# A change to a kernel

A Trainium2 kernel in raw Bass. Each change is traced through the code before it is run; then its result is given, and at the end why.

## The inputs

From the reference program:

~~~python
D_MODEL = 1024
BATCH = 1
SEQ = 512
DEPTH = 2
DEC_BATCH = 8
DEC_SEQ = 4
PAST_LEN = 1024
PAGE_SIZE = 128
N_ATTN_LAYERS = (DEPTH + 1) // 2
N_CONV_LAYERS = DEPTH // 2
A_WIDTH = D_MODEL // 2
HD_A = 64
H_A = A_WIDTH // (2 * HD_A)
DK_A = 2 * HD_A
DV_A = 2 * HD_A
B_WIDTH = D_MODEL - A_WIDTH
CONV_B_WIDTH = 31
C_WIDTH = D_MODEL
CONV_C_WIDTH = 3
IN_EVEN = 3 * A_WIDTH + 2 * B_WIDTH
N_GROUPS = 4
EXPERTS_PER_GROUP = 8
N_EXPERTS = N_GROUPS * EXPERTS_PER_GROUP
TOP_K_IN_GROUP = 2
F_EXPERT = 512
MOE_BLOCK = 128
Q_BLOCK = 128
ALIBI_MAX = 8.0
EPS = 1e-6
NEG_BIG = -1e30
kernel_name = 'hybrid_diffattn_conformer_shortconv_hmoe_step'
~~~

The reference program's inputs, by name, type and shape:

~~~text
x_prompt: float32 [1, 512, 1024]
x_sample: float32 [8, 4, 1024]
cache_k: float32 [1, 80, 128, 4, 128]
cache_v: float32 [1, 80, 128, 4, 128]
state_conv_b: float32 [1, 8, 30, 512]
state_conv_c: float32 [1, 8, 2, 1024]
page_table: int32 [8, 8]
c_prompt: float32 [1, 1024]
c_sample: float32 [8, 1024]
norm_mix_g: float32 [2, 1024]
norm_ffn_g: float32 [2, 1024]
w_ada: float32 [2, 1024, 6144]
b_ada: float32 [2, 6144]
w_in_a: float32 [1, 1024, 2560]
q_norm_g: float32 [1, 2, 64]
k_norm_g: float32 [1, 2, 64]
lam_q1: float32 [1, 64]
lam_k1: float32 [1, 64]
lam_q2: float32 [1, 64]
lam_k2: float32 [1, 64]
subln_g: float32 [1, 128]
convb_w: float32 [1, 31, 1, 512]
convb_b: float32 [1, 512]
convb_ln_g: float32 [1, 512]
convb_ln_b: float32 [1, 512]
w_out_a: float32 [1, 1024, 1024]
w_in_c: float32 [1, 1024, 3072]
convc_w: float32 [1, 3, 1, 1024]
w_out_c: float32 [1, 1024, 1024]
w_group: float32 [2, 1024, 4]
b_group: float32 [2, 4]
w_router: float32 [2, 1024, 32]
b_router: float32 [2, 32]
w_gate_up: float32 [2, 32, 1024, 1024]
w_down: float32 [2, 32, 512, 1024]
~~~

## The kernel

This version passes the check below. Parts that the changes do not touch are left out, as marked.

~~~python
from contextlib import ExitStack
import numpy as np
import concourse.bass as bass
from concourse import mybir
F32 = mybir.dt.float32
I32 = mybir.dt.int32
ALU = mybir.AluOpType
ACT = mybir.ActivationFunctionType
AX = mybir.AxisListType.X
P = 128
D = 1024
KD = D // P
TP, NSEQ, TS = 512, 8, 4
NS = NSEQ * TS
T = TP + NS
NT = TP // P + 1
LS = NT - 1
H, HD = 4, 64
# ... lines 19 to 22 left out
E, G, EG = 32, 4, 8
FE = 512
CAP = 64
XC = 32
NB = 1 + 16
assert CAP + XC * (NB - 1) >= T
PAIRS = E // 2
XTRA = 2 * (2 * T // XC)
XR = -(-(E * CAP + (XTRA + NB - 1) * XC) // P) * P
BIG = 1e30
EPS = 1e-6
LAM_INIT = 0.2
NR = E + G
MODS = 6
SLOT = 4096
NSLOT = 6
C_ID, C_ONE, C_UP, C_I32, C_I32M, C_GRPM, C_I32N, C_ROW, C_FAR, C_PASS, C_EPS, C_SUM, NC = (
# ... lines 40 to 77 left out
    to = np.arange(64)
    own = (to // 16 == b[:, None]) & (to // 4 % 4 == h[:, None]) & (to % 4 == t[:, None])
    return np.concatenate([past] + new + [own & (m[:, None] == k) for k in range(2)], 1).astype(np.float32)
W_PRM, W_C, W_LAM = 0, 512, 1536
W_U, W_US, W_CV, W_V, W_RAW, W_SG = 0, 2168, 3256, 5432, 7992, 9528
W_N = W_SG + T
W_PT, W_E = W_RAW, W_CV
W_QB, W_S, W_KT, W_PS, W_OS, W_CM = 1216, 2240, 3296, 7992, 8568, 9592
W_RN = W_US
# ... lines 87 to 89 left out
    2048, 2232, 2392, 2712, 2872, 3064, 3224, 3384, 3544, 3864, 4376)
assert R_TH + E * (NB - 1) <= R_EX
# ... lines 92 to 97 stand in the diff
def hybrid_step(nc, a, o):
    with ExitStack() as ctx:
        def sb(name, shape, dt=F32):
            return ctx.enter_context(nc.sbuf_tensor(name, shape, dt))
        def sem(name):
            return ctx.enter_context(nc.semaphore(name))
        ring = sb("ring", [P, NSLOT, SLOT])
        X = sb("X", [P, NT, D])
        Hb = sb("Hb", [P, NT, D])
        hT = sb("hT", [P, KD, T])
        W = sb("W", [P, W_N])
        C = sb("C", [P, NC])
        modT = sb("modT", [P, 2 * MODS * KD, 9])
# ... lines 111 to 115 left out
        lamw = sb("lamw", [P, 8])
        cT = sb("cT", [P, KD, 32])
# ... lines 118 to 123 left out
        ps = ctx.enter_context(nc.psum_tensor("ps", [P, 8, 512], F32))
        x_dram = nc.dram_tensor("x_rows", (XR, D), F32).ap()
        ident, ones, upper = C[:, C_ID:C_ID + P], C[:, C_ONE:C_ONE + P], C[:, C_UP:C_UP + P]
        epsc = C[:, C_EPS:C_EPS + 1]
        bT = prm[:, 0:96]
# ... lines 129 to 132 left out
        neglam = lamw[:, 4:5]
        def w(at, *dims, rows=P):
            v = W[0:rows, at:at + int(np.prod(dims))]
            if len(dims) == 1:
                return v
            n = "abcd"[:len(dims)]
            return v.rearrange(f"p ({' '.join(n)}) -> p {' '.join(n)}", **dict(zip(n, dims)))
        def bank(b, *dims, rows=P, at=0):
            v = ps[0:rows, b, at:at + int(np.prod(dims))]
            if len(dims) == 1:
                return v
            n = "abcd"[:len(dims)]
            return v.rearrange(f"p ({' '.join(n)}) -> p {' '.join(n)}", **dict(zip(n, dims)))
        uT, uS = w(W_U, 4, PAD + TP), w(W_US, 4, NSEQ, PAD + TS)
        cv, V, raw, sg = w(W_CV, 4, T), w(W_V, NT, 512), w(W_RAW, 3, 512), w(W_SG, T)
# ... lines 148 to 150 left out
        sq = hflat[:, 2 * H * T:2 * H * T + 512]
# ... lines 152 to 157 left out
        tflat = hT[:, :, :].rearrange("p c t -> p (c t)")
# ... lines 159 to 166 left out
        def store_rows(eng, at, y, done_sem, parts=2):
            r, n = P // parts, D // parts
            for z in range(parts):
                eng.dma_start(x_dram[at, n * z:n * z + n], y[r * z:r * z + r, :]).then_inc(done_sem, 16)
        def rows(i):
            return P if i < LS else NS
        def toks(i):
            return slice(P * i, P * i + rows(i))
        def mod(l, m):
# ... lines 176 to 185 stand in the diff
            "sp_q sp_kt sp_eva sp_evd sp_s sp_new sp_d sp_exp sp_pt sp_ptev sp_ov sp_oev sp_ot sp_h "
            "on_sq on_mm on_root on_ok ln_mm ln_x ln_sq ln_root ln_n out_dma "
            "bch_mm cg_ok z_ok vs_in vs_tr vs_ok vo_tr vo_ok dve carried rows_set pad_set c_in misc_in route_in").split()}
# ... lines 189 to 193 left out
        L = {n: sem(n) for n in per_layer}
        def layer_wait(eng, l, name, n):
            eng.wait_ge(L[name], per_layer[name] * l + n)
        M = {n: sem("m_" + n) for n in "xt_mm xa_ok xd_ok g0_mm gu_mm silu_ok h_ok ht_mm ht_ok down_mm y_ok".split()}
        x_in, y_out = ([sem(f"{n}{j}") for j in range(2)] for n in ("x_rows_in", "y_rows_out"))
        y_in = [sem(f"y_pair_in{i}") for i in range(NT)]
        F = {n: sem("f_" + n) for n in "gathered products act dve stored".split()}
        AHEAD = 2
        steps = [(c, k) for c in range(4) for k in range(BW + 1)]
        WITH_U, WITH_QK = 18, 8
        def conv_done(c, k):
# ... lines 205 to 211 stand in the diff
            n = [0]
            def link(ins):
                n[0] += 1
                ins.then_inc(S[name], 1)
                eng.wait_ge(S[name], n[0])
            return link
        def meet(eng, k):
            eng.drain().then_inc(phase_end, 1)
            eng.wait_ge(phase_end, 4 * (k + 1))
# ... lines 221 to 249 left out
        def carry(eng):
            eng.sem_inc(S["carried"], 1)
        block = ctx.enter_context(nc.Block())
        @block.sync
        def _(sp):
# ... lines 255 to 272 stand in the diff
                                 (wr[:, l, :, 0:G], a["w_group"][l].rearrange("(k p) n -> p k n", p=P)),
                                 (wr[:, l, :, G:NR], a["w_router"][l].rearrange("(k p) n -> p k n", p=P))):
                    sp.dma_start(dst, src).then_inc(S["route_in"], 16)
            sp.wait_ge(S["page_in"], 16)
            ck = a["cache_k"][0].rearrange("n r h d -> n r (h d)")
            cvd = a["cache_v"][0].rearrange("n r h d -> n r (h d)")
            def cache(s, n, src):
                for g in range(NPG):
                    page = sp.value_load(pgt[0:1, n * NPG + g:n * NPG + g + 1], min_val=0, max_val=a["cache_k"].shape[1] - 1)
                    sp.dma_start(ring[:, s, 512 * g:512 * g + 512], src[page, :, :]).then_inc(slot_in[s], 16)
# ... lines 283 to 289 stand in the diff
                cache(n % 2, n, ck)
            for n in (6, 7):
                sp.wait_ge(S["sp_kt"], 8 * (n + 1))
                cache(n % 2, n, cvd)
            def experts(l):
                gu = a["w_gate_up"][l].rearrange("e (k p) n -> e p k n", p=P)
                dn = a["w_down"][l].rearrange("e (k p) n -> e p k n", p=P)
                def part(e, j, k):
                    src = gu[e, :, 4 * k:4 * k + 4, :] if k < 2 else dn[e, :, :, :]
                    sp.dma_start(ring[:, 3 * j + k, :].rearrange("p (k n) -> p k n", k=4), src).then_inc(
                        slot_in[3 * j + k], 16)
                for s in range(NSLOT):
                    if l == 0 and s < 4:
                        sp.wait_ge(S["sp_ov"], (6, 7, 5, 8)[s])
                    elif l == 0:
                        layer_wait(sp, 0, "wo_mm", NT if s == 5 else 2 * NT)
                    elif s < 2:
                        layer_wait(sp, 1, "wo_mm", NT * (s + 1))
                    else:
                        sp.wait_ge(S["bch_mm"], 4 * (s // 3 + 1))
                    part(EG * (s // 3), s // 3, s % 3)
                def rows_in(p, j):
                    sp.wait_ge(M["xt_mm"], pdone(l, p - 2))
                    sp.dma_start(xg[:, j, :], x_dram[bass.ds(P * p, P), :]).then_inc(x_in[j], 16)
                def step(n, j, e, pair=None):
                    sp.wait_ge(M["g0_mm"], done(l, n))
                    part(e, j, 0)
                    sp.wait_ge(M["gu_mm"], done(l, n))
# ... lines 318 to 322 left out
                layer_wait(sp, l, "disp", 32 * NT)
# ... lines 324 to 335 left out
            def slots_done(l, n):
                for k, name in enumerate(("g0_mm", "gu_mm", "down_mm")):
                    sp.wait_ge(M[name], done(l, n))
# ... lines 339 to 346 left out
            sp.wait_ge(S["bch_mm"], 4)
            for s in range(2):
                load(s, woutc[:, :, 512 * s:512 * s + 512])
            experts(1)
        @block.tensor
        def _(pe):
# ... lines 353 to 360 stand in the diff
            pe.wait_ge(S["c_in"], 48)
            pe.wait_ge(S["c_ev"], 1)
            for c in range(KD):
                x = tr(ps[:, 7, 9 * c:9 * c + 9], W[0:9, W_C + P * c:W_C + P * c + P], ident[0:9, 0:9])
# ... lines 365 to 396 stand in the diff
                layer_wait(pe, l, "xn_d", 3)
# ... lines 398 to 420 left out
            def out_proj(l, yT, slots, arrived):
                for n, s in enumerate(slots):
                    pe.wait_ge(slot_in[s], arrived[n])
                    for i in range(NT):
                        u = n * NT + i
                        if u >= 4:
                            layer_wait(pe, l, "wo_mul", u - 3)
                        for k in range(KD):
                            x = mm(ps[0:rows(i), u % 4, :], yT[:, k, toks(i)], tile8(s)[:, k, :],
# ... lines 430 to 437 stand in the diff
                for s in range(2):
                    ws = tile8(s)[:, :, P * m:P * m + P]
                    for k in range(KD):
                        mm(ps[:, 2 * (m % 2) + s, :], ws[:, k, :], hT[:, k, 0:TP], start=(k == 0), stop=(k == KD - 1))
# ... lines 442 to 446 left out
            for r in range(2):
                for c in range(4):
                    x = tr(ps[:, 6 + r, 120 * c:120 * c + 120], w(W_RAW + 512 * r, 4, P, rows=120)[:, c, :],
                           ident[0:120, 0:120])
            x.then_inc(S["st_tr"], 1)
            pe.wait_ge(S["st_ev"], 2)
            pe.wait_ge(S["u_ok"], 8)
# ... lines 454 to 460 stand in the diff
                    x = mm(ps[0:rows(i), u % 4, :], hT[:, k, toks(i)], tile8(s)[:, k, :],
                           start=(k == 0), stop=(k == KD - 1))
                x.then_inc(S["tok_mm"], 1)
# ... lines 464 to 475 left out
            for c in range(4):
                x = mm(ps[:, 1, 0:NS], ones, cv[:, c, TP:T], start=(c == 0), stop=(c == 3))
            x.then_inc(S["ln_mm"], 1)
            pe.wait_ge(S["un_ok"], 1)
# ... lines 480 to 493 stand in the diff
                if u >= 2:
                    pe.wait_ge(S["at_b"], 2 * (u - 1))
                for m in range(2):
                    x = mm(ps[:, 2 * (u % 2) + m, 0:P * (i + 1)], QT[HD * m:HD * m + HD, h, P * i:P * i + P],
                           KT[HD * m:HD * m + HD, h, 0:P * (i + 1)], start=True, stop=True)
# ... lines 499 to 527 stand in the diff
            pT = w(W_PS, NPG + 1, 64)
# ... lines 529 to 535 stand in the diff
                    at = 512 * (4 * (q // 4) + g) + P * (q % 4)
                    x = tr(ps[:, 4 + q % 2, P * g:P * g + P], ring[:, n % 2, at:at + P], ident)
# ... lines 538 to 568 left out
            def weights(g):
# ... lines 570 to 576 left out
                mm(ps[0:NS, 2, 64:128], w(W_S, PAST + NS)[:, PAST:PAST + NS], cm, start=True, stop=True).then_inc(
                    S["sp_pt"], 1)
            def values(i):
                n = order_v[i]
                if n < 6:
# ... lines 582 to 588 stand in the diff
                    pe.wait_ge(S["sp_oev"], i - 1)
# ... lines 590 to 594 left out
                mm(ps[0:32, 6 + i % 2, :], pT[0:NS, NPG, at:at + 32], V[0:NS, LS, :], start=False, stop=True,
                   skip_group_check=True).then_inc(S["sp_ov"], 1)
# ... lines 597 to 639 left out
            mm(ps[:, 4, 0:H * NS], ones, sq[:, 0:H * NS], start=True, stop=True).then_inc(S["on_mm"], 1)
            pe.wait_ge(S["on_root"], H + 1)
            h_spreads(0)
            layer_wait(pe, 0, "bc_ev", 4)
# ... lines 644 to 650 stand in the diff
                    layer_wait(pe, l, "ev2a", min(2 * i + 2, 2 * LS + 1))
                    for k in range(KD):
                        x = mm(ps[0:rows(i), 5, NR * i:NR * i + NR], hT[:, k, toks(i)], wr[:, l, k, :],
# ... lines 654 to 676 left out
                mm(ps[:, 6, 0:E * NT], upper, w(R_CC, E * NT), start=False, stop=True, skip_group_check=True).then_inc(
# ... lines 678 to 773 left out
            for c in range(KD):
                if c >= 2:
                    pe.wait_ge(S["z_ok"], c - 1)
                for s in range(3):
                    r = 3 * (c // 4) + s
                    if c % 4 == 0:
                        pe.wait_ge(slot_in[r], in0[r] + 16 * PAIRS + 16)
# ... lines 781 to 798 left out
        def _(act):
            fn = nc.scalar.activation
            def copy(out, src, **k):
                return fn(out, src, ACT.Copy, **k)
            def ld(dst, src, name="params_in"):
                act.dma_start(dst, src).then_inc(S[name], 16)
            for n in ("xa_ok", "silu_ok", "y_ok"):
                act.sem_inc(M[n], AHEAD)
            for j in range(2):
                act.sem_inc(y_out[j], 32)
            act.sem_inc(F["stored"], 64)
# ... lines 810 to 815 stand in the diff
                      a["convb_b"].rearrange("l (c p) -> (l c) p", p=P), a["convb_ln_g"].rearrange("l (c p) -> (l c) p", p=P),
# ... lines 817 to 820 left out
            ld(W[0:124, 2 * P:3 * P], a["convb_w"].rearrange("l w o (c p) -> (l w o c) p", p=P))
            act.wait_ge(S["c_in"], 48)
# ... lines 823 to 844 stand in the diff
                for i in range(NT):
                    fn(Hb[0:rows(i), i, :], X[0:rows(i), i, :], ACT.Square,
                       accum_out=st[0:rows(i), i:i + 1]).then_inc(L[f"rms{r}_sum"], 1)
                layer_wait(act, l, f"rms{r}_sum", NT)
                root(st[:, 8:8 + NT], st[:, 0:NT], D).then_inc(L[f"rms{r}_root"], 1)
            def h_rows(l):
                layer_wait(act, l, "bc_mm", 1)
                for n, at in enumerate((W_AP, W_AS, W_BP, W_BS)):
                    r = NS if n % 2 else P
                    for z in range(2):
# ... lines 855 to 860 stand in the diff
            def norm_ev(l):
# ... lines 862 to 865 left out
            def gates(l, name, to=w(W_G, D), to_s=w(W_GS, D, rows=NS), b=4):
                layer_wait(act, l, name + "_mm", 1)
                for z in range(2):
                    copy(to[:, 512 * z:512 * z + 512], ps[:, b + z, :]).then_inc(L[name + "_ev"], 1)
                    copy(to_s[:, 512 * z:512 * z + 512], ps[0:NS, b + 2 + z, :]).then_inc(L[name + "_ev"], 1)
            act.wait_ge(S["x_in"], 32)
            act.wait_ge(S["pad_set"], 1)
            norm(0)
            meet(act, 0)
# ... lines 875 to 880 stand in the diff
                if m >= 1:
# ... lines 882 to 884 left out
            def tok_ev(v):
                i, r = v % NT, rows(v % NT)
                act.wait_ge(S["tok_tr"], v + 1)
                fn((QT if v < NT else KT)[:, :, toks(i)], bank(6 + v % 2, H, P)[:, :, 0:r], ACT.Copy,
                   scale=HD ** -0.5 if v < NT else 1.0).then_inc(S["tok_ev"], 1)
            for u in range(3 * NT):
                i, r = u % NT, rows(u % NT)
                act.wait_ge(S["tok_mm"], u + 1)
# ... lines 893 to 896 left out
                if u >= 2 * NT:
                    copy(V[0:r, i, :], ps[0:r, u % 4, :]).then_inc(S["tok_copy"], 1)
# ... lines 899 to 905 left out
                copy(raw[0:r, u % 3, :], ps[0:r, u % 4, :]).then_inc(S["tok_copy"], 1)
# ... lines 907 to 909 left out
                fn(sq[0:r, :], raw[0:r, u % 3, :], ACT.Square).then_inc(S["tok_sq"], 1)
                act.wait_ge(S["tok_ss"], u + 1)
                root(st[0:r, 32:40], st[0:r, 24:32], HD).then_inc(S["tok_root"], 1)
                if u >= 1:
# ... lines 914 to 923 stand in the diff
                    act.wait_ge(S["ln_mm"], c)
                fn(w(W_RAW, 2, T)[:, c % 2, :], cv[:, c, :], ACT.Square).then_inc(S["ln_sq"], 1)
# ... lines 926 to 931 stand in the diff
            act.wait_ge(S["uo_ev"], 2)
            act.dma_start(o["conv_b_prompt"][0, 0], so[0:PAD, 0:512]).then_inc(S["out_dma"], 16)
            act.dma_start(o["conv_b_sample"][0, :, 0:PAD - TS, :], a["state_conv_b"][0, :, TS:PAD, :]).then_inc(
                S["out_dma"], 16)
# ... lines 936 to 944 stand in the diff
                act.wait_ge(S["at_m"], u + 1)
                for m in range(2):
                    fn(e[:, 2 * (u % 2) + m, 0:n], e[:, 2 * (u % 2) + m, 0:n], ACT.Exp, bias=st[:, 4 * (u % 2) + 2 + m:4 * (u % 2) + 3 + m],
# ... lines 948 to 974 stand in the diff
            probs = w(W_S, PAST + NS)
            def keys(n, qs):
                for q in qs:
# ... lines 978 to 980 left out
                    copy(w(W_KT, 2 * H, 512)[:, q, :], ps[:, 4, :]).then_inc(S["sp_eva"], 1)
# ... lines 982 to 984 left out
            def weights(g):
# ... lines 986 to 988 left out
                copy(w(W_PS, 64 * NPG), ps[:, 3, :]).then_inc(S["sp_ptev"], 1)
                copy(w(W_PS + 64 * NPG, 64, rows=NS), ps[0:NS, 2, 64:128]).then_inc(S["sp_ptev"], 1)
            def values(i):
# ... lines 992 to 994 left out
                copy(w(W_OS, 2, 512)[:, i % 2, :], ps[:, 6 + i % 2, :]).then_inc(S["sp_oev"], 1)
# ... lines 996 to 1076 left out
            for c in range(KD):
# ... lines 1078 to 1081 left out
                copy(g[:, 0:TP], ps[:, 4 * (c % 2) + 1, :]).then_inc(S["cg_ok"], 1)
                copy(g[:, TP:T], ps[:, 4 * (c % 2) + 3, NS:2 * NS]).then_inc(S["cg_ok"], 1)
            meet(act, 9)
            act.wait_ge(S["vo_tr"], 1)
            for z in range(2):
                copy(tflat[0:2, 512 * z:512 * z + 512], ps[0:2, z, :]).then_inc(S["vo_ok"], 1)
                copy(tflat[0:NS, D + 512 * z:D + 512 * z + 512], ps[0:NS, 2 + z, :]).then_inc(S["vo_ok"], 1)
            act.wait_ge(S["vo_ok"], 4)
            act.dma_start(o["conv_c_prompt"][0, 0], tflat[0:2, 0:D]).then_inc(S["out_dma"], 16)
            for s in range(NSEQ):
                act.dma_start(o["conv_c_sample"][0, s], tflat[TS * s + 2:TS * s + 4, D:2 * D]).then_inc(S["out_dma"], 16)
            gates(1, "gate")
            act.wait_ge(S["out_dma"], 160 + 144)
            ffn(1, 10)
            for i in range(NT):
                layer_wait(act, 1, "y_add", i + 1)
                dst = o["y_prompt"][0, toks(i), :] if i < LS else o["y_sample"].rearrange("s t d -> (s t) d")
                act.dma_start(dst, X[0:rows(i), i, :]).then_inc(S["out_dma"], 16)
            act.wait_ge(S["out_dma"], 304 + 16 * NT)
        @block.vector
        def _(dve):
            v = nc.vector
            link = linker(dve, "dve")
            tt, ts, stt = v.tensor_tensor, v.tensor_scalar, v.scalar_tensor_tensor
            def b3(x, n):
                return x.unsqueeze(len(x.shape)).to_broadcast(list(x.shape) + [n])
            for n in ("xd_ok", "h_ok", "ht_ok"):
# ... lines 1109 to 1124 stand in the diff
            def norm(l):
                layer_wait(dve, l, "rms1_root", 1)
                v.reciprocal(st[:, 16:16 + NT], st[:, 8:8 + NT]).then_inc(L["rms1_inv"], 1)
                layer_wait(dve, l, "rms1_inv", 1)
# ... lines 1129 to 1145 stand in the diff
                    layer_wait(dve, l, "tr1", c + 1)
                    ts(hT[:, c, 0:TP], ps[:, c % 4, :], scT[:, l, c, 0:1], mod(l, 0)[:, c, 0:1], ALU.mult,
# ... lines 1148 to 1151 left out
                tt(hs, hs, b3(mod(l, 0)[:, :, 1:9], TS), ALU.add).then_inc(L["ev1d"], 1)
# ... lines 1153 to 1170 left out
            for m in range(4):
                dve.wait_ge(S["u_sig"], 2 * m + 2)
                tt(uT[:, m, PAD:PAD + TP], ps[:, 2 * (m % 2), :], sg[:, 0:TP], ALU.mult).then_inc(S["u_ok"], 1)
# ... lines 1174 to 1179 left out
            for r in range(2):
                v.tensor_copy(uS[:, :, 4 * r:4 * r + 4, 0:PAD], bank(6 + r, 4, 4, PAD)).then_inc(S["st_ev"], 1)
            dve.wait_ge(S["st_ev"], 2)
            dve.wait_ge(S["u_ok"], 8)
            for u in range(2 * NT):
                r = rows(u % NT)
                dve.wait_ge(S["tok_sq"], u + 1)
                v.tensor_reduce(st[0:r, 24:32], sq[0:r, :].rearrange("p (g d) -> p g d", d=HD), AX, ALU.add).then_inc(
# ... lines 1188 to 1191 left out
                tt(rv, rv, b3(st[0:r, 40:48], HD), ALU.mult).then_inc(S["tok_n"], 1)
# ... lines 1193 to 1201 left out
            v.tensor_copy(w(W_SG, 4, NSEQ, TS), uS[:, :, :, PAD:PAD + TS]).then_inc(S["un_ok"], 1)
            dve.wait_ge(S["ln_mm"], 1)
            for c in range(4):
                stt(out=cv[:, c, 0:TP], in0=ps[:, 0, :], scalar=-1.0 / 512, in1=cv[:, c, 0:TP], op0=ALU.mult,
# ... lines 1206 to 1215 stand in the diff
            bias = w(0, H, TP)
            def maxima(u):
                h, i = divmod(u, 4)
# ... lines 1219 to 1225 left out
                                           accum_out=st[:, s + m:s + m + 1]).then_inc(S["at_b"], 1)
                dve.wait_ge(S["at_b"], 2 * u + 2)
# ... lines 1228 to 1234 stand in the diff
            maxima(0)
            for u in range(4 * H):
# ... lines 1237 to 1242 left out
                link(ts(st[:, 16:17], st[:, at + 1:at + 2], neglam, None, ALU.mult))
# ... lines 1244 to 1252 stand in the diff
                for m in range(2):
                    r = slice(HD * m, HD * m + HD)
# ... lines 1255 to 1494 left out
        def _(pool):
            g = nc.gpsimd
            meet(pool, 0)
            for u in range(2 * NT):
                i, r = u % NT, rows(u % NT)
                pool.wait_ge(S["tok_n"], u + 1)
                pool.wait_ge(S["misc_in"], 96)
                rv = raw[0:r, u % 3, :].rearrange("p (h d) -> p h d", h=H)
                g.tensor_tensor(rv, rv, qkg[0:r, u // NT:u // NT + 1, :].to_broadcast([r, H, P]), ALU.mult).then_inc(
# ... lines 1504 to 1511 left out
            for i in range(NT):
# ... lines 1513 to 1515 left out
                pool.dma_start(dst, V[0:rows(i), i, :]).then_inc(S["kv_out"], 16)
# ... lines 1517 to 1519 left out
            def cache(n):
                for k in range(NPG):
# ... lines 1522 to 1532 stand in the diff
            meet(pool, 4)
# ... lines 1534 to 1541 left out
            pool.wait_ge(S["rows_set"], 16)
            out_add(0)
            def ffn(l, k0):
                layer_wait(pool, l, "h_ok", NT)
                layer_wait(pool, l, "idx_ok", 1)
                for i in range(NT):
                    for k in range(2):
                        g.indirect_dma_start(out=x_dram, out_offset=bass.IndirectOffsetOnAxis(
                            ap=idx[0:rows(i), k, i:i + 1], axis=0), in_=Hb[0:rows(i), i, :], in_offset=None,
                            bounds_check=XR - 1, oob_is_err=False).then_inc(L["disp"], 16)
# ... lines 1552 to 1554 left out
                def step(n, j, p, lane, nxt=None):
                    def one_pass(c):
                        pool.wait_ge(F["products"], c * 4 - 3)
                        carry(pool)
                        pool.dma_start(xg2, x_dram[bass.ds(c * XC + (E * CAP - XC), XC), :]).then_inc(F["gathered"], 16)
# ... lines 1560 to 1596 left out
    given.update(consts=constants(), prompt_bias=prompt_bias(), sample_bias=sample_bias(), slot_numbers=slot_numbers())
# ... lines 1598 to 1605 left out
~~~

## The check

Each version is built for the chip and then run in the instruction-level simulator with its race detector on. The run must end, and the outputs must be finite and agree with the reference within bounds. A version can fail by a data race, a semaphore race, a deadlock, NaN or inf, wrong values, a read of memory that it has not written, or a refusal by the build. The simulator fills memory that was never written with NaN and refuses most reads of bytes that still belong to an earlier tile. The race detector takes semaphore waits and drains, with what follows from them, as order. Queue order serves between TensorE's matmuls and transposes, except in the row-tile case below; on another engine it does not order a compute instruction's write after an earlier compute instruction's read, whatever the distance. It also counts as data races, when nothing orders them, two engines on one PSUM bank and 32-partition quadrant, reads included; two matmuls from different row tiles of one tiling mode into one bank and quadrant; and two Pool instructions in which different Q7 cores both read or both write the same 16 partitions, the cores being counted from each operand's start partition. A wait on an engine's compute instruction covers its earlier compute instructions. Most reads of SBUF or PSUM bytes last written under another tensor's name are refused, padding included.

## Change 1, to the kernel above

~~~diff
--- before.py
+++ after.py
@@ -92,6 +92,7 @@
 W_XG, W_XT, W_HH, W_HT, W_Y = 0, 2048, 4096, 4608, 5120
 W_XG2, W_XT2, W_HH2, W_HT2, W_Y2, W_G2 = 6144, 7168, 7680, 7936, 8192, 8704
 W_ROW = 2048
+W_AR = W_US + 512
 W_G, W_YB, W_SC, W_GS = 0, 1024, 2048, 8192
 W_RA, W_RB = 9760, 8448
 assert W_RA + KD * NS <= W_N and W_RB + KD * NS <= W_G2 and R_EX + 6 * 48 <= W_BP and W_G2 + D <= W_RA
@@ -176,10 +177,9 @@
             return modT[:, MODS * KD * l + KD * m:MODS * KD * l + KD * m + KD, :]
         slot_in = [sem(f"slot_in{s}") for s in range(NSLOT)]
         v_in = [sem(f"v_in{j}") for j in range(2)]
-        slot_free = [sem(f"slot_free{s}") for s in range(NSLOT)]
         phase_end = sem("phase_end")
         S = {n: sem(n) for n in (
-            "params_in x_in page_in c_tr c_ev row_ok row_tr prm_tr lam_sum lam_exp ada_ev "
+            "params_in x_in page_in c_tr c_ev ada_mm row_ok row_tr prm_tr lam_sum lam_exp ada_ev "
             "u_mm u_sig u_ok u_state st_tr st_ev conv un_ok uo_tr uo_ev "
             "tok_mm tok_copy tok_sq tok_ss tok_root tok_n tok_g tok_tr tok_ev kv_out "
             "bias_in at_s at_b at_m at_e at_p at_tr at_pt at_o at_ov "
@@ -205,7 +205,12 @@
             return steps.index((c, k)) + 1
         order_v = (0, 1, 2, 3, 4, 6, 7, 5)
         seq = 16 * NPG
-        in0 = [80 + 5 * seq] * 2 + [80, 80, 96, 80]
+        in0 = [16 + 5 * seq] * 2 + [112, 112, 128, 112]
+        ADA, ADA0 = 4 * NSLOT, 4
+        def ada_slot(n):
+            return 2 + n if n < ADA0 else (5, 2, 3, 4)[n % 4]
+        def ada_in(n):
+            return 16 if n < ADA0 else 16 * (n // 4) if n % 4 == 0 else 16 * (n // 4 + 2)
         in1 = [in0[s] + 16 * PAIRS + (32 if s < 2 else 16) for s in range(NSLOT)]
         base_in = [in0, in1]
         def linker(eng, name):
@@ -255,18 +260,19 @@
             def load(s, src):
                 sp.dma_start(ring[:, s, :].rearrange("p (k n) -> p k n", k=KD), src).then_inc(slot_in[s], 16)
             ada = a["w_ada"].rearrange("l (k p) n -> l p k n", p=P)
-            with sp.Fori(0, 2) as l:
-                with sp.Fori(0, 2) as h:
-                    for s in range(NSLOT):
-                        sp.wait_ge(slot_free[s], 2 * l + h + 1)
-                        load(s, ada[l, :, :, bass.ds(h * (3 * D) + 512 * s, 512)])
+            def ada_load(n):
+                l, b = divmod(n, ADA // 2)
+                load(ada_slot(n), ada[l, :, :, 512 * b:512 * b + 512])
+            for n in range(ADA0):
+                ada_load(n)
             wina = a["w_in_a"][0].rearrange("(k p) n -> p k n", p=P)
             for s, col in enumerate((3, 4, 0, 1, 2)):
-                sp.wait_ge(slot_free[s], 5)
+                if s >= 2:
+                    sp.wait_ge(S["ada_mm"], s - 1)
                 load(s, wina[:, :, 512 * col:512 * col + 512])
+            sp.wait_ge(S["ada_mm"], ADA0)
+            ada_load(ADA0)
             wouta = a["w_out_a"][0].rearrange("(k p) n -> p k n", p=P)
-            sp.wait_ge(slot_free[5], 5)
-            load(5, wouta[:, :, 0:512])
             for l in range(2):
                 for dst, src in ((rb[:, l, 0:G], a["b_group"][l:l + 1, :].to_broadcast([P, G])),
                                  (rb[:, l, G:NR], a["b_router"][l:l + 1, :].to_broadcast([P, E])),
@@ -283,7 +289,15 @@
             sp.wait_ge(S["u_mm"], 4)
             cache(0, 0, ck)
             cache(1, 1, ck)
-            sp.wait_ge(S["tok_mm"], 3 * NT)
+            for n in range(ADA0 + 1, ADA):
+                if n < ADA0 + 4:
+                    sp.wait_ge(S["tok_mm"], NT * (n - ADA0))
+                else:
+                    sp.wait_ge(S["ada_mm"], n - 3)
+                ada_load(n)
+            sp.wait_ge(S["ada_mm"], ADA - 3)
+            load(5, wouta[:, :, 0:512])
+            sp.wait_ge(S["ada_mm"], ADA)
             load(4, wouta[:, :, 512:1024])
             for n in range(2, NSEQ):
                 sp.wait_ge(S["sp_kt"], 8 * (n - 1))
@@ -353,8 +367,6 @@
             mm, tr = nc.tensor.matmul, nc.tensor.transpose
             def tile8(s):
                 return ring[:, s, :].rearrange("p (k n) -> p k n", k=KD)
-            for s in range(NSLOT):
-                pe.sem_inc(slot_free[s], 1)
             for n in ("xt_mm", "g0_mm", "gu_mm", "ht_mm", "down_mm"):
                 pe.sem_inc(M[n], AHEAD)
             pe.sem_inc(F["products"], 4)
@@ -365,32 +377,33 @@
             x.then_inc(S["c_tr"], 1)
             pe.wait_ge(S["c_ev"], 2)
             pe.wait_ge(S["pad_set"], 2)
-            def row_turns(it, s):
-                n = NSLOT * it + s
+            def ada_product(n, b):
+                pe.wait_ge(slot_in[ada_slot(n)], ada_in(n))
+                for k in range(KD):
+                    z = 32 * (k % 4)
+                    x = mm(ps[z:z + 32, b, :], cT[:, k, :], tile8(ada_slot(n))[:, k, :], start=(k < 4), stop=(k >= 4),
+                           skip_group_check=True)
+                x.then_inc(S["ada_mm"], 1)
+            def row_turns(n, b, at):
                 pe.wait_ge(S["row_ok"], n + 1)
-                pe.wait_ge(S["ada_ev"], n + 1)
-                carry(pe)
                 for m in range(4):
-                    x = mm(ps[:, 2 + s % 2, 9 * m:9 * m + 9], w(W_ROW, 2, 4, P)[:, s % 2, m, :], C[:, C_SUM:C_SUM + 9],
-                           start=True, stop=True)
+                    x = mm(ps[:, b, 9 * m:9 * m + 9], w(at, 4, P)[:, m, :], C[:, C_SUM:C_SUM + 9], start=True, stop=True)
                 x.then_inc(S["row_tr"], 1)
-            pe.sem_inc(S["row_tr"], 2)
-            pe.wait_ge(S["params_in"], 16 * 9)
-            tr(ps[:, 6, 0:96], W[0:96, 0:P], ident[0:96, 0:96])
-            tr(ps[:, 6, 96:165], W[0:69, P:2 * P], ident[0:69, 0:69])
-            tr(ps[:, 6, 165:289], W[0:124, 2 * P:3 * P], ident[0:124, 0:124]).then_inc(S["prm_tr"], 1)
-            with pe.Fori(0, 4) as it:
-                for s in range(NSLOT):
-                    pe.wait_ge(slot_in[s], 16 * it + 16)
-                    if s >= 2:
-                        pe.wait_ge(S["row_ok"], NSLOT * it + (s - 1))
-                    for k in range(KD):
-                        z = 32 * (k % 4)
-                        x = mm(ps[z:z + 32, s % 2, :], cT[:, k, :], tile8(s)[:, k, :], start=(k < 4), stop=(k >= 4))
-                    x.then_inc(slot_free[s], 1)
-                    if s >= 1:
-                        row_turns(it, s - 1)
-                row_turns(it, NSLOT - 1)
+            for n in range(ADA0):
+                if n >= 2:
+                    pe.wait_ge(S["row_ok"], n - 1)
+                ada_product(n, n % 2)
+                if n == 0:
+                    pe.wait_ge(S["params_in"], 16 * 9)
+                    tr(ps[:, 6, 0:96], W[0:96, 0:P], ident[0:96, 0:96])
+                    tr(ps[:, 6, 96:165], W[0:69, P:2 * P], ident[0:69, 0:69])
+                    tr(ps[:, 6, 165:289], W[0:124, 2 * P:3 * P], ident[0:124, 0:124]).then_inc(S["prm_tr"], 1)
+                    continue
+                if n >= 3:
+                    pe.wait_ge(S["ada_ev"], n - 2)
+                row_turns(n - 1, 2 + (n - 1) % 2, W_ROW + 512 * ((n - 1) % 2))
+            pe.wait_ge(S["ada_ev"], ADA0 - 2)
+            row_turns(ADA0 - 1, 2 + (ADA0 - 1) % 2, W_ROW + 512 * ((ADA0 - 1) % 2))
             meet(pe, 0)
             def norm_transposes(l):
                 layer_wait(pe, l, "xn_a", 2)
@@ -430,8 +443,8 @@
                                    start=(k == 0), stop=(k == KD - 1))
                         x.then_inc(L["wo_mm"], 1)
             norm_transposes(0)
-            pe.wait_ge(slot_in[0], 80)
-            pe.wait_ge(slot_in[1], 80)
+            pe.wait_ge(slot_in[0], 16)
+            pe.wait_ge(slot_in[1], 16)
             for m in range(4):
                 if m >= 2:
                     pe.wait_ge(S["u_ok"], 2 * (m - 1))
@@ -454,7 +467,7 @@
             for u in range(3 * NT):
                 s, i = 2 + u // NT, u % NT
                 if i == 0:
-                    pe.wait_ge(slot_in[s], 80)
+                    pe.wait_ge(slot_in[s], 32)
                 if u >= 4:
                     pe.wait_ge(S["tok_copy"], u - 3)
                 for k in range(KD):
@@ -480,14 +493,21 @@
             for c in range(4):
                 tr(ps[0:PAD, 6, P * c:P * c + P], uT[:, c, TP:TP + PAD], ident)
             for c in range(4):
-                x = tr(ps[0:NS, 7, P * c:P * c + P], w(W_SG, 4, NS)[:, c, :], ident)
+                x = tr(ps[0:NS, 4, P * c:P * c + P], w(W_SG, 4, NS)[:, c, :], ident)
             x.then_inc(S["uo_tr"], 1)
+            ada_product(4, 7)
             for c in range(4):
                 pe.wait_ge(S["ln_sq"], c + 1)
                 v = w(W_RAW, 2, T)[:, c % 2, :]
                 mm(ps[:, 2, :], ones, v[:, 0:TP], start=(c == 0), stop=(c == 3), skip_group_check=True)
                 x = mm(ps[:, 3, 0:NS], ones, v[:, TP:T], start=(c == 0), stop=(c == 3), skip_group_check=True)
                 x.then_inc(S["ln_mm"], 1)
+                if c == 1:
+                    row_turns(4, 7, W_AR)
+            for n in (5, 6):
+                pe.wait_ge(S["ada_ev"], n)
+                ada_product(n, 7)
+                row_turns(n, 7, W_AR)
             meet(pe, 2)
             def scores(u):
                 h, i = divmod(u, 4)
@@ -499,29 +519,35 @@
                 x.then_inc(S["at_s"], 1)
             def norm_sums(h):
                 pe.wait_ge(S["on_sq"], h + 1)
-                mm(ps[:, 6 + h % 2, :], ones, sq, start=True, stop=True).then_inc(S["on_mm"], 1)
+                mm(ps[:, 6, :], ones, sq, start=True, stop=True).then_inc(S["on_mm"], 1)
             scores(0)
             for u in range(4 * H):
                 h, i = divmod(u, 4)
                 if u + 1 < 4 * H:
                     scores(u + 1)
+                pe.wait_ge(S["ada_ev"], u + 7)
+                ada_product(u + 7, 7)
                 pe.wait_ge(S["at_p"], u + 1)
                 if u >= 2:
                     pe.wait_ge(S["at_pt"], u - 1)
                 for c in range(i + 1):
                     x = tr(ps[:, 4 + u % 2, P * c:P * c + P], w(W_E, 4, 4, P)[:, 2 * (u % 2), c, :], ident)
                 x.then_inc(S["at_tr"], 1)
+                row_turns(u + 7, 7, W_AR)
                 if i == 3:
                     pe.wait_ge(S["at_pt"], u + 1)
-                    if h >= 2:
-                        pe.wait_ge(S["on_root"], h - 1)
+                    if h >= 1:
+                        pe.wait_ge(S["on_root"], h)
                     for c in range(4):
-                        x = mm(ps[:, 6 + h % 2, P * c:TP], V[:, c, P * h:P * h + P], w(W_PT, 4, TP)[:, c, P * c:TP],
+                        x = mm(ps[:, 6, P * c:TP], V[:, c, P * h:P * h + P], w(W_PT, 4, TP)[:, c, P * c:TP],
                                start=(c == 0), stop=(c == 3), skip_group_check=True)
                     x.then_inc(S["at_o"], 1)
                 if i == 1 and h >= 1:
                     norm_sums(h - 1)
+            pe.wait_ge(S["ada_ev"], ADA - 1)
+            ada_product(ADA - 1, 7)
             norm_sums(H - 1)
+            row_turns(ADA - 1, 7, W_AR)
             meet(pe, 3)
             QB = w(W_QB, NSEQ, H, 32)
             kt = w(W_KT, 2 * H, 512)
@@ -529,7 +555,7 @@
             def key_turns(n, q):
                 c = 8 * n + q
                 if q == 0:
-                    pe.wait_ge(slot_in[n % 2], seq * (n // 2) + seq + 80)
+                    pe.wait_ge(slot_in[n % 2], seq * (n // 2) + seq + 16)
                 if c >= 2:
                     pe.wait_ge(S["sp_eva" if q % 2 == 0 else "sp_evd"], c // 2)
                 for g in range(4):
@@ -582,7 +608,7 @@
                     pe.wait_ge(v_in[n % 2], seq * (n // 2) + seq)
                     s = 2 + n % 2
                 else:
-                    pe.wait_ge(slot_in[n % 2], 5 * seq + 80)
+                    pe.wait_ge(slot_in[n % 2], 5 * seq + 16)
                     s = n % 2
                 pe.wait_ge(S["sp_ptev"], 2 * (n // 4) + 2)
                 if i >= 2:
@@ -644,7 +670,7 @@
             spread(0, 3, mod(0, 2), 0).then_inc(L["gate_mm"], 1)
             meet(pe, 5)
             layer_wait(pe, 0, "gate_ev", 4)
-            out_proj(0, hT, (5, 4), (80, 96))
+            out_proj(0, hT, (5, 4), (in0[5], in0[4]))
             def ffn(l, k0):
                 layer_wait(pe, l, "wo_mul", 2 * NT)
                 def logits(i):
@@ -810,6 +836,8 @@
             ld(W[0:1, W_C:W_C + D], a["c_prompt"], "c_in")
             ld(W[1:9, W_C:W_C + D], a["c_sample"], "c_in")
             ld(C[:, :], a["consts"], "c_in")
+            act.dma_start(X[:, 0:4, :], a["x_prompt"][0].rearrange("(i p) d -> p i d", p=P)).then_inc(S["x_in"], 16)
+            act.dma_start(X[0:NS, LS, :], a["x_sample"].rearrange("s t d -> (s t) d")).then_inc(S["x_in"], 16)
             ld(W[0:96, 0:P], a["b_ada"].rearrange("l (m p) -> (l m) p", p=P))
             at = 0
             for v in (a["norm_mix_g"].rearrange("l (c p) -> (l c) p", p=P), a["norm_ffn_g"].rearrange("l (c p) -> (l c) p", p=P),
@@ -823,22 +851,19 @@
             fn(W[0:9, W_C:W_C + D], W[0:9, W_C:W_C + D], ACT.Silu).then_inc(S["c_ev"], 1)
             act.wait_ge(S["c_tr"], 1)
             copy(cT[:, :, 0:9], bank(7, KD, 9)).then_inc(S["c_ev"], 1)
-            act.dma_start(X[:, 0:4, :], a["x_prompt"][0].rearrange("(i p) d -> p i d", p=P)).then_inc(S["x_in"], 16)
-            act.dma_start(X[0:NS, LS, :], a["x_sample"].rearrange("s t d -> (s t) d")).then_inc(S["x_in"], 16)
             act.dma_start(pgt[:, :], a["page_table"].rearrange("s g -> (s g)").rearrange("(o n) -> o n", o=1)).then_inc(
                 S["page_in"], 16)
             for q, n in enumerate(("q_norm_g", "k_norm_g")):
                 ld(qkg[:, q, :], a[n].rearrange("l m d -> l (m d)").to_broadcast([P, P]), "misc_in")
             for q, n in enumerate(("lam_q1", "lam_k1", "lam_q2", "lam_k2")):
                 ld(w(W_LAM, 4, HD)[:, q, :], a[n].to_broadcast([P, HD]), "misc_in")
+            def ada_row(n, b, at):
+                act.wait_ge(S["ada_mm"], n + 1)
+                copy(w(at, 512), ps[:, b, :]).then_inc(S["row_ok"], 1)
+            ada_row(0, 0, W_ROW)
+            ada_row(1, 1, W_ROW + 512)
             act.wait_ge(S["lam_sum"], 1)
             fn(lamw[:, 2:4], lamw[:, 0:2], ACT.Exp).then_inc(S["lam_exp"], 1)
-            with act.Fori(0, 4) as it:
-                for s in range(NSLOT):
-                    n = NSLOT * it + s
-                    act.wait_ge(slot_free[s], it + 2)
-                    act.wait_ge(S["row_tr"], n + 1)
-                    copy(w(W_ROW, 2, 512)[:, s % 2, :], ps[:, s % 2, :]).then_inc(S["row_ok"], 1)
             def root(out, src, n):
                 return fn(out, src, ACT.Sqrt, scale=1.0 / n, bias=epsc[0:src.shape[0], :])
             def rms(l, r):
@@ -855,6 +880,10 @@
                         copy(w(at + 512 * z, 512, rows=r), ps[0:r, 2 * n + z, :]).then_inc(L["bc_ev"], 1)
             def norm(l):
                 rms(l, 1)
+                if l == 0:
+                    for n in range(2, ADA0):
+                        act.wait_ge(S["row_tr"], n - 1)
+                        ada_row(n, n % 2, W_ROW + 512 * (n % 2))
                 layer_wait(act, l, "rms1_inv", 1)
                 for i in range(2):
                     fn(Hb[:, i, :], X[:, i, :], ACT.Copy, scale=st[:, 16 + i:17 + i]).then_inc(L["xn_a"], 1)
@@ -875,6 +904,8 @@
             for r in range(2):
                 act.dma_start(w(W_RAW + 512 * r, 512, rows=120),
                               a["state_conv_b"][0, 4 * r:4 * r + 4].rearrange("s t c -> (s t) c")).then_inc(S["u_state"], 16)
+            act.dma_start(x_dram.rearrange("(n p) d -> p n d", p=P), X[:, 0:1, :].to_broadcast([P, XR // P, D])).then_inc(
+                S["rows_set"], 16)
             norm_ev(0)
             for m in range(4):
                 act.wait_ge(S["u_mm"], m + 1)
@@ -914,10 +945,11 @@
                     tok_ev(u - 1)
             meet(act, 1)
             act.wait_ge(S["uo_tr"], 1)
-            so = w(W_US, 2 * 512)
+            so = tflat
             act.dma_start(w(0, H * TP), a["prompt_bias"]).then_inc(S["bias_in"], 16)
             copy(so[0:PAD, 0:512], ps[0:PAD, 6, :]).then_inc(S["uo_ev"], 1)
-            copy(so[0:NS, 512:1024], ps[0:NS, 7, :]).then_inc(S["uo_ev"], 1)
+            copy(so[0:NS, 512:1024], ps[0:NS, 4, :]).then_inc(S["uo_ev"], 1)
+            ada_row(4, 7, W_AR)
             for c in range(4):
                 act.wait_ge(S["ln_x"], 2 * c + 2)
                 if c >= 2:
@@ -926,6 +958,7 @@
             act.wait_ge(S["ln_mm"], 5)
             root(sg[:, 0:TP], ps[:, 2, :], 512).then_inc(S["ln_root"], 1)
             root(sg[:, TP:T], ps[:, 3, 0:NS], 512).then_inc(S["ln_root"], 1)
+            ada_row(5, 7, W_AR)
             for c in range(4):
                 act.wait_ge(S["ln_n"], c + 1)
                 fn(hT[:, 4 + c, :], cv[:, c, :], ACT.Silu, scale=lng[:, c:c + 1], bias=lnb[:, c:c + 1])
@@ -936,9 +969,8 @@
             for s in range(NSEQ):
                 act.dma_start(o["conv_b_sample"][0, s, PAD - TS:PAD, :], so[TS * s:TS * s + TS, 512:1024]).then_inc(
                     S["out_dma"], 16)
+            ada_row(6, 7, W_AR)
             meet(act, 2)
-            act.dma_start(x_dram.rearrange("(n p) d -> p n d", p=P), X[:, 0:1, :].to_broadcast([P, XR // P, D])).then_inc(
-                S["rows_set"], 16)
             e = w(W_E, 4, TP)
             def exps(u):
                 n = P * (u % 4 + 1)
@@ -948,27 +980,29 @@
                        accum_out=st[:, 8 + 2 * (u % 2) + m:9 + 2 * (u % 2) + m]).then_inc(S["at_e"], 1)
             def norm_root(h):
                 act.wait_ge(S["on_mm"], h + 1)
-                if h == 0:
-                    act.wait_ge(S["out_dma"], 160)
-                if h >= 2:
-                    act.wait_ge(S["on_ok"], h - 1)
-                root(w(W_RN, 2, TP)[:, h % 2, :], ps[:, 6 + h % 2, :], 2 * HD).then_inc(S["on_root"], 1)
+                if h >= 1:
+                    act.wait_ge(S["on_ok"], h)
+                root(w(W_RN, TP), ps[:, 6, :], 2 * HD).then_inc(S["on_root"], 1)
             exps(0)
             for u in range(4 * H):
                 h, i = divmod(u, 4)
                 if u + 1 < 4 * H:
                     exps(u + 1)
+                ada_row(u + 7, 7, W_AR)
                 act.wait_ge(S["at_tr"], u + 1)
                 if i == 0 and h >= 1:
                     act.wait_ge(S["at_o"], h)
                 copy(w(W_PT, 4, TP)[:, 0:i + 1, P * i:P * i + P], bank(4 + u % 2, i + 1, P)).then_inc(S["at_pt"], 1)
                 if i == 3:
                     act.wait_ge(S["at_o"], h + 1)
-                    copy(hT[:, h, 0:TP], ps[:, 6 + h % 2, :]).then_inc(S["at_ov"], 1)
+                    if h == 0:
+                        act.wait_ge(S["out_dma"], 160)
+                    copy(hT[:, h, 0:TP], ps[:, 6, :]).then_inc(S["at_ov"], 1)
                     act.wait_ge(S["at_ov"], h + 1)
                     fn(sq, hT[:, h, 0:TP], ACT.Square).then_inc(S["on_sq"], 1)
                 if i == 1 and h >= 1:
                     norm_root(h - 1)
+            ada_row(ADA - 1, 7, W_AR)
             norm_root(H - 1)
             meet(act, 3)
             act.dma_start(w(0, W_QB), a["sample_bias"]).then_inc(S["bias_in"], 16)
@@ -1109,16 +1143,6 @@
                 dve.sem_inc(M[n], AHEAD)
             v.memset(st[:, :], 1.0).then_inc(S["pad_set"], 1)
             v.memset(cT[:, :, 9:32], 0.0).then_inc(S["pad_set"], 1)
-            dve.wait_ge(S["misc_in"], 96)
-            dve.wait_ge(S["c_in"], 48)
-            lv = w(W_LAM, 4, HD)
-            for q in range(2):
-                link(tt(lv[:, 2 * q, :], lv[:, 2 * q, :], lv[:, 2 * q + 1, :], ALU.mult))
-                link(v.tensor_reduce(lamw[:, q:q + 1], lv[:, 2 * q, :], AX, ALU.add))
-            link(v.tensor_copy(lamw[:, 5:6], lamw[:, 1:2]))
-            v.tensor_copy(lamw[:, 6:7], lamw[:, 0:1]).then_inc(S["lam_sum"], 1)
-            dve.wait_ge(S["lam_exp"], 1)
-            link(stt(out=neglam, in0=lamw[:, 3:4], scalar=-LAM_INIT, in1=lamw[:, 2:3], op0=ALU.add, op1=ALU.subtract))
             dve.wait_ge(S["prm_tr"], 1)
             link(v.tensor_copy(prm[:, :], ps[:, 6, 0:289]))
             link(ts(subg, subg, 1.0 - LAM_INIT, None, ALU.mult))
@@ -1129,17 +1153,29 @@
                 for i in range(2, NT):
                     ts(Hb[0:rows(i), i, :], X[0:rows(i), i, :], st[0:rows(i), 16 + i:17 + i], None,
                        ALU.mult).then_inc(L["xn_d"], 1)
-            dve.sem_inc(S["ada_ev"], 2)
-            with dve.Fori(0, 4) as it:
-                for s in range(NSLOT):
-                    dve.wait_ge(S["row_tr"], NSLOT * it + (s + 3))
-                    tt(modT[:, bass.ds(it * 24 + 4 * s, 4), :], bank(2 + s % 2, 4, 9),
-                       b3(bT[:, bass.ds(it * 24 + 4 * s, 4)], 9), ALU.add).then_inc(S["ada_ev"], 1)
-            dve.wait_ge(S["ada_ev"], 4 * NSLOT + 2)
-            norm(0)
-            for n in range(4):
+            def ada_mod(n, b):
+                dve.wait_ge(S["row_tr"], n + 1)
+                tt(modT[:, 4 * n:4 * n + 4, :], bank(b, 4, 9), b3(bT[:, 4 * n:4 * n + 4], 9), ALU.add).then_inc(S["ada_ev"], 1)
+            def scale_of(n):
                 link(stt(out=scT[:, n, :, :], in0=mod(n % 2, 1 if n < 2 else 4), scalar=1.0, in1=b3(gT[:, n, :], 9),
                          op0=ALU.add, op1=ALU.mult))
+            ada_mod(0, 2)
+            dve.wait_ge(S["misc_in"], 96)
+            dve.wait_ge(S["c_in"], 48)
+            lv = w(W_LAM, 4, HD)
+            for q in range(2):
+                link(tt(lv[:, 2 * q, :], lv[:, 2 * q, :], lv[:, 2 * q + 1, :], ALU.mult))
+                link(v.tensor_reduce(lamw[:, q:q + 1], lv[:, 2 * q, :], AX, ALU.add))
+            link(v.tensor_copy(lamw[:, 5:6], lamw[:, 1:2]))
+            v.tensor_copy(lamw[:, 6:7], lamw[:, 0:1]).then_inc(S["lam_sum"], 1)
+            ada_mod(1, 3)
+            dve.wait_ge(S["lam_exp"], 1)
+            link(stt(out=neglam, in0=lamw[:, 3:4], scalar=-LAM_INIT, in1=lamw[:, 2:3], op0=ALU.add, op1=ALU.subtract))
+            norm(0)
+            for n in range(2, ADA0):
+                ada_mod(n, 2 + n % 2)
+            dve.wait_ge(S["ada_ev"], ADA0)
+            scale_of(0)
             meet(dve, 0)
             def norm_ev(l):
                 for c in range(1, KD, 2):
@@ -1206,10 +1242,13 @@
                     op1=ALU.add).then_inc(S["ln_x"], 1)
                 stt(out=cv[:, c, TP:T], in0=ps[:, 1, 0:NS], scalar=-1.0 / 512, in1=cv[:, c, TP:T], op0=ALU.mult,
                     op1=ALU.add).then_inc(S["ln_x"], 1)
+            ada_mod(4, 7)
             dve.wait_ge(S["ln_root"], 2)
             link(v.reciprocal(sg, sg))
             for c in range(4):
                 tt(cv[:, c, :], cv[:, c, :], sg, ALU.mult).then_inc(S["ln_n"], 1)
+            for n in (5, 6):
+                ada_mod(n, 7)
             meet(dve, 2)
             dve.wait_ge(S["bias_in"], 16)
             e = w(W_E, 4, TP)
@@ -1228,7 +1267,7 @@
                 ts(st[:, s + 2:s + 4], st[:, s:s + 2], -1.0, None, ALU.mult).then_inc(S["at_m"], 1)
             def norm_scale(h):
                 dve.wait_ge(S["on_root"], h + 1)
-                r = w(W_RN, 2, TP)[:, h % 2, :]
+                r = w(W_RN, TP)
                 link(v.reciprocal(r, r))
                 stt(out=hT[:, h, 0:TP], in0=hT[:, h, 0:TP], scalar=subg, in1=r, op0=ALU.mult, op1=ALU.mult).then_inc(
                     S["on_ok"], 1)
@@ -1244,9 +1283,14 @@
                 e0, e1 = e[:, 2 * (u % 2), 0:n], e[:, 2 * (u % 2) + 1, 0:n]
                 link(ts(e1, e1, st[:, 16:17], None, ALU.mult))
                 stt(out=e0, in0=e0, scalar=st[:, at:at + 1], in1=e1, op0=ALU.mult, op1=ALU.add).then_inc(S["at_p"], 1)
+                ada_mod(u + 7, 7)
                 if u % 4 == 2 and u > 4:
                     norm_scale(u // 4 - 1)
+            ada_mod(ADA - 1, 7)
             norm_scale(H - 1)
+            dve.wait_ge(S["ada_ev"], ADA)
+            for n in range(1, 4):
+                scale_of(n)
             meet(dve, 3)
             link(v.memset(w(W_QB, NSEQ * H * 32), 0.0))
             for b in range(4):
@@ -1522,11 +1566,11 @@
                     page = pool.value_load(pgt[0:1, n * NPG + k:n * NPG + k + 1], min_val=0,
                                            max_val=a["cache_v"].shape[1] - 1)
                     pool.dma_start(ring[:, 2 + n % 2, 512 * k:512 * k + 512], cvp[page, :, :]).then_inc(v_in[n % 2], 16)
+            meet(pool, 2)
+            meet(pool, 3)
             pool.wait_ge(S["page_in"], 16)
             cache(0)
             cache(1)
-            meet(pool, 2)
-            meet(pool, 3)
             for n in range(2, 6):
                 pool.wait_ge(S["sp_ov"], n - 1)
                 cache(n)
~~~

### Trace

1. Hunks in order.
 - W_AR = W_US+512, a 512-wide row buffer.
 - `slot_free` goes, `ada_mm` arrives.
 - `in0` becomes 16+5·seq (twice), 112, 112, 128, 112. New `ADA=24`, `ADA0=4`, `ada_slot`, `ada_in`.
 - SP: the Fori over ada loads becomes `ada_load` 0..3, w_in_a into slots 0..4, `ada_load(4)`, later `ada_load` 5..23, then w_out_a into slots 5 and 4.
 - PE: `ada_product`/`row_turns`, four before meet 0 (banks 0/1, 2/3), three in phase 2, sixteen in attention and one after it (bank 7). The sample transposes move to bank 4, attention outputs and norm sums to bank 6 only.
 - ACT: X loads earlier, `ada_row` copies, `so` moves to `tflat`, the x_dram fill moves earlier, W_RN single.
 - DVE: lambda work moves, `ada_mod`, `scale_of`.
 - Pool: page loads move behind meets 2 and 3.

2. Slot map. For n<4, `2 + n` gives slots 2,3,4,5. From 4 on, `(5, 2, 3, 4)[n % 4]` gives 4→5, 5→2, 6→3, 7→4, 8→5, up to 20→5, 23→4. Loads per slot:
 - slot 2: n=0, w_in_a, 5, 9, 13, 17, 21 = 7 loads = 112;
 - slot 3: n=1, w_in_a, 6, 10, 14, 18, 22 = 112;
 - slot 4: n=2, w_in_a, 7, 11, 15, 19, 23, w_out_a = 128;
 - slot 5: n=3, 4, 8, 12, 16, 20, w_out_a = 7 loads = 112.
All agree with `in0`.

3. Do the waits in `ada_in` name the right load? For n=5 (slot 2) the value wanted is 48, and `16 * (n // 4 + 2)` is 48. For n=7, 48, right. For n=23 (slot 4): seventh load, 112, and 16·(5+2)=112. For n%4==0 the formula is `16 * (n // 4)`. At n=4 that is 16, while slot 5 received n=3 as its first load (16) and n=4 as its second (32). At n=8 it gives 32 against 48; at n=20 it gives 80 against 96. Every slot-5 wait after the first is one load short.

4. Could another chain order load 4 before product 4? SP issues it after `sp.wait_ge(S["ada_mm"], ADA0)`, that is after product 3, which itself had waited for slot_in[5] >= 16. So the semaphore already stands at 16 when load 4 is issued, and PE's `pe.wait_ge(slot_in[ada_slot(n)], ada_in(n))` for n=4 passes without it. PE's other ring waits before that are slot_in[2..4] >= 16, slot_in[0], [1] >= 16 and slot_in[2..4] >= 32, all of loads issued before load 4. The `u_mm`, `tok_mm` and `uo_tr` values are compute increments. `meet` is shown on PE, ACT, DVE and Pool, with a count of 4, and SP is not in it. The route_in and cache DMAs come after load 4, but the printed PE code before product 4 waits on neither, and the Trainium skill ("DMA: Bandwidth & Descriptors") says completion is not FIFO per issuing engine, only the full increment showing that the data landed. Thus the DMA write of ring[:,5,:] and the matmul reads by product 4 have nothing between them.

5. The same on slot 5 at n=8. SP issues load 8 after ada_mm >= 5, product 4. Product 8 at u=1 waits for 32, which load 4 alone supplies; so load 8 writes against product 8's read as well. Since load 4 was never waited for before load 8's issue, both can be in flight on one semaphore. Load 8's pair comes later than the pair at n=4. If load 8 is late, the old weights would give wrong modulation values; that depends on timing.

6. Prelude, for anything met sooner. Product 2 into bank 0 waits row_ok >= 1, product 3 into bank 1 waits row_ok >= 2. row_turns(2) into bank 2 waits ada_ev >= 1, row_turns(3) into bank 3 waits ada_ev >= 2. ACT overwrites W_ROW for n=2 after row_tr >= 1. Progress: ACT's rows 0 and 1 precede its lam_sum wait, and DVE's `ada_mod(0, 2)` needs only row_tr 1. `ada_mod(1, 3)` needs row_ok 2, present. In norm(0), `rms` precedes the two ada_row calls, so DVE receives rms1_root before row 2 is needed. No cycle shows.

7. Modulation at phase 0: n=0..3 covers chunks 0..15, mod(0,0) and mod(0,1), which `scale_of(0)` and norm_ev read. ada_ev >= 4 precedes it. The remaining scales wait for ADA, before meet 3.

8. Buffers in phase 2. W_AR spans 2680..3192, inside uS (2168..3256). The first ada_row there waits ada_mm 5, and product 4 follows PE's un_ok wait, the DVE copy out of uS. W_RN is 2168..2680 and ends exactly at W_AR. `so = tflat` uses 1024 floats of hT, chunks 0 and 1, whose token matmuls lie before meet 1; the Silu writes chunks 4..7. The first attention copy into hT waits out_dma 160.

9. Bank 7 and W_AR reuse: row_turns(n) waits row_ok n+1, so ACT has read the product. Each product n from 5 on waits ada_ev n, so DVE has read the turned sums, and PE's row_turns(n-1) lies before it, which protects W_AR from ada_row(n). Phase 2 order on ACT: row 4, squares, roots, row 5, Silu, row 6. PE's row_turns(4) at c==1 needs row 4 only, so it proceeds.

10. Bank 6 in attention: output h waits on_root h, norm_sums(h) waits on_sq, which follows at_ov. ACT's second use of W_RN waits on_ok h. The head-0 cycle: norm_scale(h-1) on DVE at i==2 follows norm_root(h-1) at i==1. No circular wait appears.

11. Ring reuse elsewhere. Loads 5, 6, 7 wait tok_mm 5, 10, 15 with NT=5, matching slots 2, 3, 4. Load n>=8 waits ada_mm n-3, the product n-4 of the same slot. w_out_a in slot 5 waits 21 (product 20), in slot 4 waits 24. Pool's pages in slots 2 and 3 follow meet 3, after product 23. These hold for reads before writes; only the arrival wait of slot 5 is short.

12. Weighing. The reliable fault is the missing arrival order for slot 5: at n=4 PE reads what SP's DMA writes, with no wait covering it, on every schedule, even if the transfer happens to have landed. The missing wait for load 8 at n=8 and possible stale weights rank after it. The forecast is a data race on ring slot 5, reported by the race detector.

Verdict before the run: it fails with a data race (chance of passing: 4 in 100).

### Result

The version failed with a data race.

~~~text
RaceCondition: Single-core race (core 0)
READ(ring) without proper synchronization with prior op WRITE(ring) that updates slot_in5 to 32, but this READ only waited on slot_in5 >= 16. The prior op is SDMA packets on HWDGE queue of SP (qSPDynamicHW) engines 0,1,2,3,4,5,6,7,8,9,10,11,12,13,14,15 (#9 on engine 0).
Prior Instruction I-65 :  SP DMACopy wait:S[ada_mm]>=4 out=[dt.float32@ring_set+20480:[[24576, 128], [512, 8], [1, 512]]] in=[dt.float32@in_w_ada_dram_set+2048:[[6144, 128], [786432, 8], [1, 512]]] queue=qSPDynamicHW mode=Copy oob_is_err=True cce_op=AluOpType.bypass single_packet=False ant_dge_precooked=True  update:S[slot_in5]+=16
Current Instruction I-2124 :  PE Matmult wait:S[slot_in5]>=16 out=[dt.float32@ps_set+3584:[[4096, 32], [1, 512]]] in=[dt.float32@ring_set+20480:[[24576, 128], [1, 512]], dt.float32@cT_set:[[256, 128], [1, 32]]] start_tensor_calc=True stop_tensor_calc=False tile_size=(128, 32) tile_position=(0, 0) 
~~~

## Trying a fix

Steps 3 and 4 found it: product 4, I-2124, waits slot_in5 >= 16, which load 3 alone supplies, while I-65 is load 4 and brings 32. The n % 4 == 0 branch of `ada_in` omits load 3 at n = 8, 12, 16 and 20 too; each needs 16 more.

~~~diff
--- before.py
+++ after.py
@@ -211,5 +211,5 @@
             return 2 + n if n < ADA0 else (5, 2, 3, 4)[n % 4]
         def ada_in(n):
-            return 16 if n < ADA0 else 16 * (n // 4) if n % 4 == 0 else 16 * (n // 4 + 2)
+            return 16 if n < ADA0 else 16 * (n // 4 + 1) if n % 4 == 0 else 16 * (n // 4 + 2)
         in1 = [in0[s] + 16 * PAIRS + (32 if s < 2 else 16) for s in range(NSLOT)]
         base_in = [in0, in1]
~~~

Slot 5 now waits for 32, 48, 64, 80 and 96 at n = 4, 8, 12, 16 and 20, and `in0[5]` = 112 follows with w_out_a. Each next load is issued after the product that waited for the previous one, so the shared semaphore is unambiguous. No new cycle appears, since load 4 needs only product 3. The remaining risk is a fault hidden behind the first, in the reuse of bank 7, `W_AR` or `tflat` beside left-out lines. Chance of passing: 82 in 100.

The patched version passed the check.

The pass confirms that 32 for load 4 and 48 to 96 for the later slot-5 loads close the race; the patched version was not run on a chip. The patch cures the fault: each of these products now waits for its own load. It gives up no part of the change, only a start before the weights' arrival was known. The printed code shows no other place to mend.

## Why change 1 failed

The rule that decides the case is that a wait on a slot's semaphore, taken by itself, covers a load only if it asks for the full count up to and including that load. It comes from the message and from the Trainium skill's DMA page: only the full increment shows that data landed. Before the change each slot received one ada load per pass, and PE waited for `16 * it + 16`, so every load was counted.

A chip is exposed too. If the DMA is late, the product reads old or mixed weights; whether it would be late is not run.

The trace in hindsight. The right cause was reached. Steps 3 and 4 decided it.

Step 3's "Every slot-5 wait after the first is one load short" holds for the waits of `ada_in`, which that step is about: products 4, 8, 12, 16 and 20. The later `out_proj` wait uses `in0[5]` = 112, which matches seven loads, as step 2 counted.

The second fault, in step 5 (32 against 48 at n=8), comes from the same formula, and the patched version does not have it. Since the patched version differs from the failing one only in this formula, its pass also bears out, for the check, what steps 6 to 11 found on progress, buffers and banks.

To carry over. When a change feeds ring slots by a computed map and waits by a computed count, list the loads of each slot in issue order and compare the count for every residue, especially where a prologue gives one slot an extra load.
